# A change to a kernel

A Trainium2 kernel in Tile. Each change is traced through the code before it is run; then its result is given, and at the end why.

## The inputs

From the reference program:

~~~python
D_MODEL = 2048
BATCH = 1
SEQ = 512
DEPTH = 1
DEC_BATCH = 1
DEC_SEQ = 64
PAST_LEN = 1024
CHUNK = 64
MIX_WIDTH = D_MODEL
GLA_WIDTH = MIX_WIDTH // 2
GLA_HEADS = 4
GLA_DV = GLA_WIDTH // GLA_HEADS
GLA_DK = GLA_DV // 2
GLA_GATE_RANK = 16
GLA_GATE_NORM = 16.0
GDN_WIDTH = MIX_WIDTH - GLA_WIDTH
GDN_HEADS = 8
GDN_DV = GDN_WIDTH // GDN_HEADS
GDN_DK = 128
GDN_CONV = 4
GDN_CONV_DIM = 2 * GDN_HEADS * GDN_DK + GDN_WIDTH
D_FF = 5632
FFN_CONV = 3
N_MOD = 6
EPS = 1e-6
IN_SIZES = (GLA_HEADS * GLA_DK, GLA_HEADS * GLA_DK, GLA_WIDTH, GLA_WIDTH, GLA_GATE_RANK,
            GDN_HEADS * GDN_DK, GDN_HEADS * GDN_DK, GDN_WIDTH, GDN_WIDTH, GDN_HEADS, GDN_HEADS)
D_IN = sum(IN_SIZES)
IN_OFFSETS = tuple(int(v) for v in np.cumsum(IN_SIZES)[:-1])
kernel_name = 'hymba_gla_gdn_convglu_adaln_stream'
~~~

The reference program's inputs, by name, type and shape:

~~~text
x_prompt: float32 [1, 512, 2048]
x_sample: float32 [1, 64, 2048]
c_prompt: float32 [1, 2048]
c_sample: float32 [1, 2048]
state_gla: float32 [1, 1, 4, 128, 256]
state_gdn: float32 [1, 1, 8, 128, 128]
state_gdn_conv: float32 [1, 1, 3, 3072]
state_ffn_conv: float32 [1, 1, 2, 5632]
w_ada: float32 [1, 2048, 12288]
b_ada: float32 [1, 12288]
norm1: float32 [1, 2048]
w_in: float32 [1, 2048, 7200]
gla_wg: float32 [1, 16, 512]
gla_bg: float32 [1, 512]
gla_norm: float32 [1, 256]
gdn_conv_w: float32 [1, 4, 3072]
gdn_a_log: float32 [1, 8]
gdn_dt_bias: float32 [1, 8]
gdn_norm: float32 [1, 128]
w_out: float32 [1, 2048, 2048]
norm2: float32 [1, 2048]
w_up: float32 [1, 2048, 11264]
ffn_conv_w: float32 [1, 3, 5632]
ffn_conv_b: float32 [1, 5632]
w_down: float32 [1, 5632, 2048]
final_norm: float32 [2048]
~~~

## The kernel

This version passes the check below. Parts that the changes do not touch are left out, as marked.

~~~python
from contextlib import ExitStack, nullcontext
import numpy as np
import concourse.bass as bass
import concourse.tile as tile
from concourse import mybir
F32 = mybir.dt.float32
F32R = mybir.dt.float32r
I32 = mybir.dt.int32
AF = mybir.ActivationFunctionType
ALU = mybir.AluOpType
PSUM = bass.MemoryType.PSUM
DRAM = bass.MemoryType.DRAM
P = 128
D = 2048
KD = 16
TP, TS = 512, 64
HP, HS, HT = 256, 32, 288
NFF = 44
EPS = 1e-6
HZ, ZS = 290, 258
X_AT = (1, 2, 3, 4, 5)
AHEAD, JOB_AHEAD = 80, 80
JOB_RATE, ADA_RATE = 1.0, 0.72
TICK_US, HOP_US, DMA_US, ISSUE_US = 0.795, 0.25, 2.6, 0.5
ADA_BACKLOG, ADA_CREDIT = 1.0, 200.0
OP_US = {"V": (0.12, 1 / 960.0), "A": (0.10, 1 / 960.0), "G": (0.45, 1 / 400.0)}
ADA_AHEAD = 3
LATE = 3
N_EARLY = 4
N_EXTRA = 24
N_HRAW = 9
N_RAW = 6
# ... lines 33 to 39 stand in the diff
B11, T1, T2, B21, T3, B22, T4 = range(7)
LEVELS = (1, 2, 4, 8, 16, 32, 64)
def _pair_mask(s):
    r = np.arange(P)
    same = (r[:, None] // (2 * s)) == (r[None, :] // (2 * s))
    m = same & ((r[:, None] // s) % 2 == 0)
    return m[:, (r // s) % 2 == 1].astype(np.float32)
def _shape_constants():
    r = np.arange(P)
    bd = (r[:, None] // 64) == (r[None, :] // 64)
# ... lines 50 to 76 left out
class Kern:
    def __init__(self, tc, ctx, i, o):
        self.tc, self.nc, self.ctx, self.i, self.o = tc, tc.nc, ctx, i, o
        self.n = 0
        self.cp = ctx.enter_context(tc.tile_pool(name="cp", bufs=1, side="left"))
# ... lines 82 to 96 left out
    def name(self, s):
        self.n += 1
        return f"{s}_{self.n}"
# ... lines 100 to 107 left out
    def junk(self):
        if not self.scrap:
            self.scrap.append(self.kp.tile([P, P], F32, name="scrap"))
# ... lines 111 to 113 left out
    def rsqrt(self, out, src, n, parts=P):
        self.tv.tensor_scalar_add(out[:parts, :n], src[:parts, :n], EPS)
        self.pool.tensor_tensor(out[:parts, :n], out[:parts, :n], self.mhalf[:parts, :n], op=ALU.pow)
# ... lines 117 to 129 left out
    def gdn(self, qF, kF, x, gain, hcols, gb, s0, s_out, o_put, last_level):
# ... lines 131 to 139 left out
        for b in range(4):
            A.activation(dl[:, b], gb[:, b], AF.Relu, bias=ngcol[:, b:b + 1])
            A.activation(du[:, b], gb[:, b], AF.Relu, bias=gcol[:, b:b + 1], scale=-1.0)
        A.activation(dl, dl, AF.Exp, scale=-1.0)
        A.activation(du, du, AF.Exp, scale=-1.0)
# ... lines 145 to 154 left out
        for b in range(4):
            A.activation(junk, kps[:, b], AF.Square, accum_out=ss[:, b:b + 1])
            A.activation(kT[:, b], kps[:, b], AF.Copy, scale=wk[:, b:b + 1])
        yield from self.until()
        yield from self.rsqrt_steps(kt[:, 0], ss, 4)
        V.tensor_tensor(kt[:, 1], kt[:, 0], kt[:, 0], op=ALU.mult)
        V.tensor_tensor(kt[:, 0], kt[:, 0], beta, op=ALU.mult)
        V.tensor_tensor(kt[:, 2], kt[:, 1], nbe, op=ALU.mult)
        V.tensor_tensor(kt[:, 1], kt[:, 1], nbeta, op=ALU.mult)
        yield from self.until()
        for b in range(4):
            A.activation(dl[:, b], dl[:, b], AF.Copy, scale=kt[:, 1, b:b + 1])
# ... lines 167 to 181 left out
        V.tensor_tensor(a, ps, dl, op=ALU.mult)
# ... lines 183 to 186 left out
        V.tensor_tensor(du, ps, du, op=ALU.mult)
        V.tensor_tensor(qF, qF, gb, op=ALU.mult)
# ... lines 189 to 195 left out
        for s in (16, 32):
# ... lines 197 to 201 left out
            V.tensor_tensor(pm.rearrange("p (b n) -> p b n", b=4), ps[:, :256].rearrange("p (b n) -> p b n", b=4),
                            mask4(c[f"p{s}"]), op=ALU.mult)
# ... lines 204 to 207 left out
            V.tensor_tensor(uh, uh, row4(ps[:, :256], s), op=ALU.add)
            yield from self.hop()
            if s < last_level:
                A.activation(half(t, s, 0), half(self.transpose4(u), s, 0), AF.Copy)
# ... lines 212 to 226 left out
        for b in range(4):
            A.activation(vb[:, b], vps[:, b], AF.Copy, scale=kt[:, 0, b:b + 1])
# ... lines 229 to 231 left out
        for b in range(4):
            parts = [(0, P, st)] if not pair else [(0, 64, s0[2 * b]), (64, P, s0[2 * b + 1])]
            if parts[0][2] is not None:
                ps, r = self.bank(), self.half()
                for lo, hi, s_ in parts:
                    T.matmul(ps[lo:hi, :P], kF[:, b, lo:hi], s_, start=True, stop=True)
                V.scalar_tensor_tensor(r, ps[:, :P], kt[:, 2, b:b + 1], vb[:, b], op0=ALU.mult, op1=ALU.add)
# ... lines 239 to 245 left out
            A.activation(w, ps[:, :P], AF.Copy)
            yield from self.hop()
            for n, (lo, hi, s_) in enumerate(parts):
# ... lines 249 to 253 left out
                else:
                    e = self.g_egs[:, 2 * b + n:2 * b + n + 1] if pair else egl[:, b:b + 1]
                    V.scalar_tensor_tensor(sn, s_, e, ps[:, :P], op0=ALU.mult, op1=ALU.add)
# ... lines 257 to 260 left out
            if parts[0][2] is None:
                T.matmul(ps[:, :P], du[:, b], w, start=True, stop=True)
            else:
                T.matmul(ps[:, :P], du[:, b], w, start=True, stop=False)
                for lo, hi, s_ in parts:
                    T.matmul(ps[lo:hi, :P], qF[:, b, lo:hi], s_, start=False, stop=True)
            A.activation(ops[:, b], ps[:, :P], AF.Copy, scale=rq[:, b:b + 1])
# ... lines 268 to 272 left out
        for b in range(4):
            A.activation(junk, ops[:, b], AF.Square, scale=float(P) ** -0.5, accum_out=ss[:, b:b + 1])
        yield from self.until()
        yield from self.rsqrt_steps(rr, ss, 4)
        for b in range(4):
            A.activation(ops[:, b], ops[:, b], AF.Copy, scale=rr[:, b:b + 1])
        yield from self.hop()
        fps = self.transpose4(ops)
        A.activation(kF, fps, AF.Copy, scale=gain)
        yield from self.until()
        yield from self.wait_for(x, "gate")
        V.tensor_tensor(kF, kF, x["gate"](), op=ALU.mult)
        yield from self.hop()
        o_put(kF)
    def charge(self, key, n, extra=0.0):
        base, per = OP_US[key]
        start = max(self.free[key], self.now + HOP_US, self.chain or 0.0)
        self.free[key] = end = start + base + per * n + extra
        if self.chain is not None:
            self.chain = end
# ... lines 293 to 300 left out
    def wait_for(self, x, name):
        while name not in x or self.now < x[name, "at"]:
# ... lines 303 to 305 left out
    def timed(self, f, *a):
        old, self.chain = self.chain, self.now
        r = f(*a)
        end, self.chain = self.chain + HOP_US, old
        return r, end
# ... lines 311 to 314 left out
    def until(self):
        while self.now < self.chain + HOP_US:
# ... lines 317 to 322 left out
    def inverse16(self, a, work):
# ... lines 324 to 339 left out
        for i in range(1, 15):
            rest = slice(i + 1, 16)
            sh = [32, 15 - i, i]
            G.tensor_tensor(xt[:, rest, :i], xx[:, rest, i:i + 1].to_broadcast(sh), xx[:, i:i + 1, :i].to_broadcast(sh), op=ALU.mult)
            G.tensor_tensor(xx[:, rest, :i], xx[:, rest, :i], xt[:, rest, :i], op=ALU.add)
# ... lines 345 to 357 left out
        for w, x in enumerate((t, u)):
            self.tv.tensor_tensor(x.rearrange("p b (n j) -> p b n j", n=8), cm[:, w].unsqueeze(2).to_broadcast(sh),
                                    c["bd16"].rearrange("p (n j) -> p n j", n=8).unsqueeze(1).to_broadcast(sh), op=ALU.mult)
        yield from self.hop()
        return u, t
    def gla(self, nb, qF, kF, g, x, s0, s_out, o_put):
# ... lines 364 to 374 left out
        V.tensor_tensor(at, ps, self.bc4(c["ident"], nb), op=ALU.mult)
        yield
        for s in LEVELS:
            if pair and s == 64:
                continue
# ... lines 380 to 384 left out
            V.tensor_tensor(ev[:, :, 0], ref, gv[:, :, 0], op=ALU.subtract)
            V.tensor_tensor(ev[:, :, 1], gv[:, :, 1], ref, op=ALU.subtract)
            A.activation(e, e, AF.Exp, scale=1.0 / 16.0)
# ... lines 388 to 391 left out
            V.tensor_tensor(qc.rearrange("p (n s) -> p n s", s=s), qv[:, :, 1], ev[:, :, 1], op=ALU.mult)
            kv = kF.rearrange("p b t -> p (b t)").rearrange("p (n h s) -> p n h s", h=2, s=s)
            V.tensor_tensor(ev[:, :, 0], kv[:, :, 0], ev[:, :, 0], op=ALU.mult)
# ... lines 395 to 404 left out
        A.activation(qd, g, AF.Exp, scale=1.0 / 16.0)
        yield from self.until()
        V.tensor_tensor(qd, qd, qF, op=ALU.mult)
# ... lines 408 to 411 left out
        V.tensor_tensor(kd.rearrange("p (n s) -> p n s", s=seg),
                        gs[:, :, seg - 1:seg].to_broadcast([P, nseg, seg]), gs, op=ALU.subtract)
        yield from self.until()
        A.activation(kd, kd, AF.Exp, scale=1.0 / 16.0)
        yield from self.until()
        kd3 = kd.rearrange("p (b t) -> p b t", b=nb)
        V.tensor_tensor(kd3, kd3, kF, op=ALU.mult)
        egl = self.small(4)
        A.activation(egl[:, :nseg].unsqueeze(2), gs[:, :, seg - 1:seg], AF.Exp, scale=1.0 / 16.0)
        kT = self.m()[:, :w].rearrange("p (b t) -> p b t", b=nb)
        yield from self.hop()
        A.activation(kT, self.transpose4(kd3, nb), AF.Copy)
# ... lines 424 to 427 left out
        ons = [self.m()[:, :512].rearrange("p (b t) -> p b t", b=2) for _ in range(nb // 2)]
        st = None
        for b in range(nb):
            if b % 2 == 0:
                ops = self.bank().rearrange("p (b t) -> p b t", b=2)
            parts = [(0, P, st)] if not pair else [(0, 64, s0[2 * b]), (64, P, s0[2 * b + 1])]
            first = parts[0][2] is None
            T.matmul(ops[:, b % 2], at[:, b], vT[b], start=True, stop=first)
            if not first:
                for lo, hi, s_ in parts:
                    T.matmul(ops[lo:hi, b % 2], qd[:, b, lo:hi], s_, start=False, stop=True)
            for n, (lo, hi, s_) in enumerate(parts):
# ... lines 440 to 444 left out
                else:
                    sc = 2 * b + n if pair else b
                    V.scalar_tensor_tensor(sn, s_, egl[:, sc:sc + 1], ps[:, :256], op0=ALU.mult, op1=ALU.add)
# ... lines 448 to 451 left out
            A.activation(junk, ops[:, b % 2], AF.Square, scale=1.0 / 16.0, accum_out=ss[:, b:b + 1])
            if b % 2 == 1:
                yield from self.until()
                yield from self.rsqrt_steps(rr[:, b - 1:b + 1], ss[:, b - 1:b + 1], 2)
                V.tensor_tensor(ons[b // 2], ops, self.col4(rr[:, b - 1:b + 1], 256), op=ALU.mult)
# ... lines 457 to 459 left out
        for f in range(2):
# ... lines 461 to 463 left out
            A.activation((qd, kd3)[f], ps[:, :w].rearrange("p (b t) -> p b t", b=nb), AF.Copy, scale=self.vec("gla_norm", f))
            yield
        yield from self.until()
        for f in range(2):
            dst = (qd, kd3)[f]
            yield from self.wait_for(x, f"gate{f}")
            V.tensor_tensor(dst, dst, x[f"gate{f}"](), op=ALU.mult)
# ... lines 471 to 473 left out
    def later(self, at, f):
        self.due.append((at, f))
    def run_due(self):
        while self.due and self.due[0][0] <= self.now:
            self.due.pop(0)[1]()
    def fewer(self, n):
        while sum(j[0].__name__ == "gdn" for j in self.jobs) > n:
            yield WAIT
    def start(self, gen, at=0.0):
        self.jobs.append([gen, max(at, self.now)])
    def spawn(self, gen):
        self.tasks.append([gen, self.now])
        self.run_tasks(self.tasks[-1:])
    def run_tasks(self, tasks):
        for j in tasks:
            self.chain = j[1]
            done = next(j[0], self) is self
            j[1], self.chain = self.chain, None
            if done:
                self.tasks.remove(j)
    def tick(self):
# ... lines 495 to 498 left out
        while self.at_job >= 1:
# ... lines 500 to 502 left out
        while self.at_ada >= 1 and self.free["V"] - self.now < ADA_BACKLOG:
            r = next(self.ada, self)
# ... lines 505 to 507 left out
    def job_step(self):
        for j in list(self.jobs):
            self.chain = j[1]
            r = next(j[0], self)
# ... lines 512 to 516 left out
    def drain(self):
        while self.jobs or self.tasks:
# ... lines 519 to 522 left out
    def mm6(self, ps, wh, wl, act, start, stop, halves=((0, HT), (1, HT)), bank=None):
# ... lines 524 to 527 left out
                T.matmul(ps[:, h if bank is None else bank, :n], wh, x[:, h, :n], start=f, stop=False)
        for h, n in halves:
            T.matmul(ps[:, h if bank is None else bank, :n], wl, ah[:, h, :n], start=False, stop=stop)
    def gemm(self, ps, src, acts, order=None, tick=lambda: None):
        n, i = len(acts), 0
        for k0 in order or range(0, n, 8):
            k1 = min(n, k0 + 8)
            wh, wl = self.wtile(src(k0, k1))
            for k in range(k0, k1):
                self.mm6(ps, wh[:, k - k0], wl[:, k - k0], acts[k], i == 0, i == n - 1)
                tick()
# ... lines 539 to 553 stand in the diff
        return hh, hl
    def hslot(self, tag, shape):
        return self.hp.tile(shape, F32, tag=tag, name=self.name("hs"))
    def load_vectors(self):
        nc, i = self.nc, self.i
        rows = lambda a: a.rearrange("(n p) -> n p", p=P)
        rows2 = lambda a: a.rearrange("i (n p) -> i n p", p=P).rearrange("i n p -> (i n) p")
        groups = [
            [("c0", rows(i["c_prompt"][0]), 16), ("c1", rows(i["c_sample"][0]), 16)],
            [("b_ada", rows(i["b_ada"][0]), 96), ("norm1", rows(i["norm1"][0]), 16), ("norm2", rows(i["norm2"][0]), 16)],
# ... lines 564 to 595 left out
    def split(self, pool, src, tag, w, bufs, raw=None):
# ... lines 597 to 602 left out
        with self.tc.high_priority(offset=AHEAD):
            nc.sync.dma_start(raw[:, :n_].rearrange("p (k n) -> p k n", k=k), src)
            self.ta.activation(hi[:, :n_], raw[:, :n_], AF.Copy)
            self.tv.tensor_tensor(lo[:, :n_], raw[:, :n_], hi[:, :n_].bitcast(F32), op=ALU.subtract)
# ... lines 607 to 609 left out
    def head(self, pool):
        nc, i = self.nc, self.i
        V, A, T = nc.vector, nc.scalar, nc.tensor
        xT = pool.tile([P, KD, 2, HT], F32, tag="xT", bufs=1, name="xT")
        places = [f"h{c}{k}" for k in range(15, 4, -1) for c in "hl"]
# ... lines 615 to 617 left out
        def x_load(b):
            n = P if b < 4 else TS
            xt[b] = [slot() for _ in range(4)]
            for q in range(4):
                f = slice(q * 512, (q + 1) * 512)
                nc.sync.dma_start(xt[b][q][:n], i["x_prompt"][0, b * P:(b + 1) * P, f] if b < 4 else i["x_sample"][0, :, f])
        def x_square(b):
            n = P if b < 4 else TS
            ms[b] = pool.tile([P, 8], F32, tag="ms4", bufs=2, name=self.name("ms4"))
            for q in range(4):
                A.activation(junk[:n], xt[b][q][:n], AF.Square, scale=float(D) ** -0.5, accum_out=ms[b][:n, q:q + 1])
                squared.append(last())
        def x_norm(b):
            n, m = P if b < 4 else TS, ms[b]
            V.tensor_reduce(m[:n, 4:5], m[:n, 0:4], axis=mybir.AxisListType.X, op=ALU.add)
# ... lines 633 to 637 left out
        def x_turn(b, middle):
            n = P if b < 4 else TS
            per = 4 if b < 4 else 8
            for k0 in range(0, KD, per):
# ... lines 642 to 647 left out
                put = (lambda o, x: A.activation(o, x, AF.Copy)) if even else V.tensor_copy
                ahead = 4 * b + (8 if k0 // per < 2 else 10)
                with self.tc.issue_after(squared[min(len(squared), ahead) - 1]):
                    if b < 4:
                        put(xT[:, k0:k0 + per, b // 2, (b % 2) * P:(b % 2 + 1) * P], ps.rearrange("p (k t) -> p k t", k=per))
                    else:
                        for h in range(2):
                            put(xT[:, k0:k0 + per, h, HP:HT], ps.rearrange("p (k h t) -> p k h t", k=per, h=2)[:, :, h])
# ... lines 656 to 672 left out
        self.mod = self.cp.tile([P, 6, KD, 2], F32, name="mod")
        s1 = self.cp.tile([P, KD, 2], F32, name="s1")
        hraw = self.hraw = lambda: pool.tile([P, 1024], F32, tag="hraw", bufs=N_HRAW, name=self.name("hraw"))
        todo = [(g, mi, k0) for g in range(len(GROUPS)) for mi in (1, 0) for k0 in range(0, KD, 4)]
        got = {}
        per_tile = lambda g: 4 if GROUPS[g][1] == 2 else 2
        def ada_ahead(n):
            for j in range(len(got), min(n, len(todo))):
                g, mi, k0 = todo[j]
                (m0, nm), per = GROUPS[g], per_tile(g)
                c0, w = mi * D + m0 * P, nm * P
                got[j] = [hraw()[:, :per * w].rearrange("p (k n) -> p k n", k=per) for _ in range(4 // per)]
# ... lines 685 to 687 left out
        def ada_fill():
            while len(got) < len(todo):
# ... lines 690 to 696 left out
        def modulation(g):
            (m0, nm), per = GROUPS[g], per_tile(g)
            w = nm * P
            for n in range(8 * g, 8 * g + 8):
                _, mi, k0 = todo[n]
# ... lines 702 to 705 left out
                    with self.tc.issue_after(last) if k == 0 else nullcontext():
                        T.matmul(ps[32 * k:32 * k + 32, :w], cs[:, k0 + k], got[n][k // per][:, k % per], start=(k0 == 0), stop=(k0 == KD - 4))
                    last = nc.cur_bb.bb.instructions[-1]
                summed[:] = [last]
                got[n] = None
                ada_fill()
                if k0 + 4 < KD:
                    yield
                    continue
                rw = pool.tile([P, 512], F32, tag="rw", bufs=1, name=self.name("rw"))
# ... lines 716 to 721 stand in the diff
                self.put_mod(mi, m0, m, nm)
                if mi == 1:
                    self.scale_mod(s1, 1, "norm1", m0, nm)
        pairs = [(g, e) for g in range(len(GROUPS)) for e in range(0, len(EARLY), 2)]
        self.h, raws = [], {}
        def w_ahead(n):
# ... lines 728 to 733 stand in the diff
        x_load(4)
        ada_ahead(4)
        v_load(1)
        ada_ahead(7)
        w_ahead(1)
        nar = self.narrow_load(*GROUPS[0])
        x_square(0)
        x_norm(0)
        x_scale(0)
        x_square(1)
        for b in range(5):
            if b < 4:
                x_norm(b + 1)
            if b < 3:
                x_square(b + 2)
            x_turn(b, (lambda b=b: x_scale(b + 1)) if b < 4 else None)
            if b > 0:
# ... lines 751 to 756 stand in the diff
        late = [lambda g=g: v_turn(g) for g in range(2, 7)]
# ... lines 758 to 768 stand in the diff
            mods = iter(()) if end else modulation(g + 1)
            units = nm * len(EARLY)
            done = stepped = 0
            def product(e, j, k):
# ... lines 773 to 781 stand in the diff
                if e == 0:
                    for k in ks:
                        if k == len(self.h):
                            make(k)
                        self.mm_narrow(k, nar[:, k - m0])
                        for j in range(2):
                            product(e, j, k)
                        if k == ks[1]:
                            w_ahead(3 * g + 3)
                    if end:
                        raw = self.xr()
                        self.ps_nar = raw[:, :2 * HT].rearrange("p (h t) -> p h t", h=2)
                        V.tensor_copy(self.ps_nar[:64], ps_nar[:64, :, :HT])
                    for j in range(2):
                        self.sum_early(j, g, ps[j], accs[j])
                    continue
                for j in range(2):
                    if e == 4 and not end and j == 0:
                        nar = self.narrow_split(pool, self.narrow_load(*GROUPS[g + 1]))
                    for k in ks:
                        if e == 4 and not end and j == 1 and k - m0 < 2:
                            make(len(self.h))
# ... lines 804 to 810 stand in the diff
                    self.sum_early(e + j, g, ps[j], accs[e + j])
            if g == 0:
                v_load(6)
            for _ in mods:
                pass
    def pair_load(self, offs, k0, n):
        raw, w = self.raw(), n * P
        for e, off in enumerate(offs):
            self.nc.sync.dma_start(raw[:, e * w:(e + 1) * w].rearrange("p (k n) -> p k n", k=n), self.w_in(off)(k0, k0 + n))
        return raw
    def pair_split(self, raw, n):
        nc, w = self.nc, n * P
        hi, lo = [self.wq.tile([P, 1024], F32R, tag="w" + c, bufs=3, name=self.name("w" + c))[:, :2 * w] for c in "hl"]
        with self.tc.high_priority(offset=AHEAD):
            nc.scalar.activation(hi, raw[:, :2 * w], AF.Copy)
            nc.vector.tensor_tensor(lo, raw[:, :2 * w], hi.bitcast(F32), op=ALU.subtract)
        return [[x[:, e * w:(e + 1) * w].rearrange("p (k n) -> p k n", k=n) for x in (hi, lo)] for e in range(2)]
    def sum_early(self, e, g, ps, acc):
        nc = self.nc
        name, _, h = EARLY[e]
        sc = Q_SCALE if name == "aq" else 1.0
        if g == 0:
            nc.scalar.activation(acc, ps[:, :, :HT], AF.Copy, scale=sc)
            return
        out = acc
        if g == len(GROUPS) - 1 and name == "q":
            out = self.ps_q0 = self.xr()[:, :2 * HT].rearrange("p (h t) -> p h t", h=2)
        nc.vector.scalar_tensor_tensor(out, ps[:, :, :HT], sc, acc, op0=ALU.mult, op1=ALU.add)
        if g == len(GROUPS) - 1 and name != "q":
            nc.sync.dma_start(self.halves(self.early[name, h]), acc[:, :, :HP])
            nc.sync.dma_start(self.halves(self.sd[name][:, h * TS:(h + 1) * TS]), acc[:, :, HP:])
    def put_mod(self, mi, k0, m, n=4):
        self.nc.vector.tensor_tensor(
            self.mod[:, mi, k0:k0 + n], m,
            self.vec("b_ada", mi * KD + k0, n).unsqueeze(2).to_broadcast([P, n, 2]), op=ALU.add)
    def scale_mod(self, out, mi, norm, k0, n=4):
        self.nc.vector.scalar_tensor_tensor(
            out[:, k0:k0 + n], self.mod[:, mi, k0:k0 + n], 1.0,
            self.vec(norm, k0, n).unsqueeze(2).to_broadcast([P, n, 2]), op0=ALU.add, op1=ALU.mult)
# ... lines 850 to 854 left out
    def pause(self, at):
        while self.now < at:
            yield WAIT
    def ada_sum(self, blk, acc):
# ... lines 859 to 866 left out
        _, at = self.timed(self.ta.activation, rows, ps[:, :256], AF.Copy)
# ... lines 868 to 871 left out
    def ada_blocks(self, blocks, accs):
# ... lines 873 to 875 left out
        for n, (blk, k0) in enumerate(todo):
            while len(got) < min(len(todo), n + 1 + (1 if self.ending else ADA_AHEAD)):
                j = len(got)
                own = lambda: self.ap.tile([P, 1024], F32, tag="aw", bufs=2, name=self.name("aw"))
                got.append(self.ada_load(*todo[j], self.xr if j % 2 and not self.ending else own))
# ... lines 881 to 885 left out
            for k in range(2):
                for s in range(2):
# ... lines 888 to 890 left out
                    else:
                        V.scalar_tensor_tensor(acc[s], w[:, k], col, acc[s], op0=ALU.mult, op1=ALU.add)
# ... lines 893 to 905 left out
    def narrow_split(self, pool, src):
# ... lines 907 to 909 left out
        nc.scalar.activation(s[:, :, 0:32], r, AF.Copy)
        nc.vector.tensor_tensor(s[:, :, 32:64], r, s[:, :, 0:32].bitcast(F32), op=ALU.subtract)
        return s
    def mm_narrow(self, k, w):
        T = self.nc.tensor
        for n, x in enumerate(self.h[k]):
            for h in range(2):
                T.matmul(self.ps_nar[:NW, h, :HT], w, x[:, h], start=(k == 0 and n == 0), stop=(k == KD - 1 and n == 1))
    def narrow(self, pool):
# ... lines 919 to 921 left out
        V.tensor_copy(na[:, :TP].rearrange("p (h t) -> p h t", h=2), self.ps_nar[:64, :, :HP])
        V.tensor_copy(na[:, TP:].rearrange("p (h t) -> p h t", h=2), self.ps_nar[:64, :, HP:HT])
# ... lines 924 to 944 left out
        A.activation(beta, br, AF.Exp, scale=-1.0)
# ... lines 946 to 948 left out
        V.tensor_tensor(ar, ar, dt, op=ALU.add)
        A.activation(y, ar, AF.Abs)
        A.activation(y, y, AF.Exp, scale=-1.0)
# ... lines 952 to 954 left out
        V.tensor_scalar(w, w, -1.0, 1e-30, op0=ALU.add, op1=ALU.max)
        V.reciprocal(w, w)
        V.tensor_tensor(w, w, y, op=ALU.mult)
        V.tensor_tensor(ln, ln, w, op=ALU.mult)
        V.scalar_tensor_tensor(ln, ar, 0.0, ln, op0=ALU.max, op1=ALU.add)
        V.scalar_tensor_tensor(ln, ln, -1.0, al, op0=ALU.mult, op1=ALU.mult)
# ... lines 961 to 979 left out
        V.tensor_tensor(self.g_wk[:, :32], last[:, :32], cum[:, :32], op=ALU.subtract)
        V.tensor_tensor(self.g_wk[:64, 32:36], last[:64, 36:40], cum[:64, 32:36], op=ALU.subtract)
        V.tensor_tensor(self.g_wk[64:, 32:36], last[64:, 32:36], cum[64:, 32:36], op=ALU.subtract)
        A.activation(self.g_wk, self.g_wk, AF.Exp)
        A.activation(self.g_nbe, cum, AF.Exp)
        V.scalar_tensor_tensor(self.g_nbe, self.g_nbe, -1.0, beta, op0=ALU.mult, op1=ALU.mult)
# ... lines 986 to 1006 left out
    def gdn_conv(self, ps, t, dst, name, h, done):
# ... lines 1008 to 1010 left out
        A.activation(cb[:, 3:515].rearrange("p (h t) -> p h t", h=2), ps[:, :, :HP], AF.Copy)
        V.tensor_copy(cb[:, 518:582].rearrange("p (h t) -> p h t", h=2), ps[:, :, HP:HT])
        V.tensor_copy(cb[:, 515:518], self.vmap["st_conv"].rearrange("p (i t) -> p t i", i=3)[:, t])
        A.activation(acc[:, :579], cb[:, 0:579], AF.Copy, scale=self.vec("gdn_conv_w", t))
        yield from self.until()
        for j in range(1, 4):
            V.scalar_tensor_tensor(acc[:, :579], cb[:, j:j + 579], self.vec("gdn_conv_w", 24 * j + t), acc[:, :579],
                                   op0=ALU.mult, op1=ALU.add)
        end = self.chain
        V.tensor_copy(self.cs[:, :, :, t], cb[:, 512:646].rearrange("p (s c) -> p s c", s=2)[:, :, 0:3])
        self.chain = end
        yield from self.until()
        A.activation(dst, acc[:, 0:512], AF.Silu)
        end = self.chain
        self.put_s(name, h, lambda s: A.activation(s, acc[:, 515:579], AF.Silu))
        done(end + HOP_US)
    def put_o(self, k, t):
        self.nc.sync.dma_start(self.od[k][:, :, :HP], t.rearrange("p b t -> p (b t)").rearrange("p (h t) -> p h t", h=2))
    def put_os(self, ks, t):
        for n, k in enumerate(ks):
            self.nc.sync.dma_start(self.od[k][:, :, HP:HT], t[:, n].rearrange("p (h t) -> p h t", h=2))
    def halves(self, ap):
        return ap.rearrange("p (h t) -> p h t", h=2)
    def gdn_heads(self):
# ... lines 1035 to 1042 left out
        def qk(h):
# ... lines 1044 to 1049 left out
            self.start(self.gdn(q, k, x, self.vec("gdn_norm", 0), slice(4 * h, 4 * h + 4),
# ... lines 1051 to 1053 left out
        def vg(h, x):
# ... lines 1055 to 1057 left out
            _, at = self.timed(A.activation, self.halves(gt), ps[:, :, :HP], AF.Silu)
            self.put_s("g", h, lambda t: A.activation(self.halves(t), ps[:, :, HP:HT], AF.Silu))
# ... lines 1060 to 1063 left out
        for h in range(8):
            if h < 7:
                xs.append(qk(h + 1))
# ... lines 1067 to 1074 left out
    def gdn_samples(self):
# ... lines 1076 to 1084 left out
        yield from self.gdn(q, k, x,
                          self.vec("gdn_norm", 0), slice(32, 36), self.decays(self.gd[32:36]), _States(self, "state_gdn", P),
# ... lines 1087 to 1104 left out
    def gla_gate(self, h, g, done):
# ... lines 1106 to 1108 left out
        parts = ((g, y, 0, TP, P), (gss, ys, TP, TS, TS))
        pss = [self.bank() for _ in parts]
        for ps, (z, t, c0, n, seg) in zip(pss, parts):
            T.matmul(ps[:, :n], self.wg[:, h * P:(h + 1) * P], self.na[:, c0:c0 + n], start=True, stop=True)
        for ps, (z, t, c0, n, seg) in zip(pss, parts):
            V.tensor_scalar_add(z, ps[:, :n], self.vec("gla_bg", h))
        yield from self.until()
        for z, t, c0, n, seg in parts:
            A.activation(t, z, AF.Abs)
        for z, t, c0, n, seg in parts:
            A.activation(t, t, AF.Exp, scale=-1.0)
        for z, t, c0, n, seg in parts:
            A.activation(t, t, AF.Ln, bias=one[:, 0:1])
        self.slower("A", 2.6)
        yield from self.until()
        for z, t, c0, n, seg in parts:
            V.scalar_tensor_tensor(t, z, 0.0, t, op0=ALU.min, op1=ALU.subtract)
            scan = lambda out, b: V.tensor_tensor_scan(out, one[:, :seg], t[:, b:b + seg], 0.0, op0=ALU.mult, op1=ALU.add)
# ... lines 1127 to 1131 left out
        done(self.chain + HOP_US)
    def gla_heads(self):
# ... lines 1134 to 1136 left out
        for h in range(4):
            self.ending = h == 3
            qk, x = [], {}
            for name, off, sc in (("aq", OFF_AQ, Q_SCALE), ("ak", OFF_AK, 1.0)):
                if (name, h) in self.early:
                    t = self.m("qkv")
                    self.nc.sync.dma_start(t, self.early[name, h])
                    qk.append(b4(t))
                    continue
                ps = self.in_tile(off + h * P)
                t = self.m("qkv")
                A.activation(self.halves(t), ps[:, :, :HP], AF.Copy, scale=sc)
                self.put_s(name, h, lambda t: A.activation(self.halves(t), ps[:, :, HP:HT], AF.Copy, scale=sc))
                qk.append(b4(t))
# ... lines 1151 to 1157 left out
            vT = [self.m().rearrange("p (b t) -> p b t", b=2) for _ in range(2)]
            for f in range(2):
                ps = self.in_tile(OFF_AV + h * 256 + f * P)
                t = self.m("qkv")
                _, at = self.timed(A.activation, self.halves(t), ps[:, :, :HP], AF.Copy)
                self.put_s(f"av{f}", h, lambda t: A.activation(self.halves(t), ps[:, :, HP:HT], AF.Copy))
                def turn(t=t, f=f, vT=vT, x=x, h=h):
                    tp = self.transpose4(b4(t))
                    for b in range(2):
                        _, at = self.timed(A.activation, vT[b][:, :, f * P:(f + 1) * P], tp[:, 2 * b:2 * b + 2], AF.Copy)
# ... lines 1168 to 1172 left out
            for f in range(2):
                ps = self.in_tile(OFF_AR + h * 256 + f * P, (8, 0) if h == 3 and f == 1 else None)
                gt = self.m("gt")
                _, at = self.timed(A.activation, self.halves(gt), ps[:, :, :HP], AF.Silu)
                self.put_s(f"ar{f}", h, lambda t: A.activation(self.halves(t), ps[:, :, HP:HT], AF.Silu))
# ... lines 1178 to 1180 left out
    def residual(self, ps, x1, gain):
        for c, z, q in ((slice(0, HP), slice(0, HP), 0), (slice(HP, HT), slice(ZS, HZ), 1)):
            self.tv.scalar_tensor_tensor(x1[:, :, z], ps[:, :, c], gain[:, q:q + 1], x1[:, :, z],
                                                op0=ALU.mult, op1=ALU.add)
    def load_o(self, k, place):
        nc = self.nc
        raw = (self.xr, self.raw)[k % 2]()
        r = raw[:, :2 * HT].rearrange("p (h t) -> p h t", h=2)
        nc.sync.dma_start(r, self.od[k])
        hh, hl = place()
        nc.scalar.activation(hh, r, AF.Copy)
        nc.vector.tensor_tensor(hl, r, hh.bitcast(F32), op=ALU.subtract)
        return hh, hl
# ... lines 1194 to 1196 left out
    def x_tile(self, m):
# ... lines 1198 to 1200 left out
        n = slice(m * P, (m + 1) * P)
        nc.sync.dma_start(raw[:, :512].rearrange("p (b t) -> p b t", b=4), i["x_prompt"][0, :, n].rearrange("(b p) n -> p b n", p=P))
        nc.sync.dma_start(raw[:TS, 512:512 + P], i["x_sample"][0, :, n])
        nc.gpsimd.memset(t[:, :, HP:ZS], 0.0)
        ps = self.transpose4(raw[:, :512].rearrange("p (b t) -> p b t", b=4))
        nc.scalar.activation(t[:, :, :HP], ps.rearrange("p (h b) t -> p h (b t)", h=2), AF.Copy)
        ps = self.bank()
        nc.tensor.transpose(ps[:, :TS], raw[:TS, 512:512 + P], self.c["ident"][:TS, :TS])
        nc.scalar.activation(t[:, :, ZS:], self.halves(ps[:, :TS]), AF.Copy)
        return t
    def x_place(self, m):
        return self.hp, f"h{'hl'[m % 2]}{m // 2}"
# ... lines 1213 to 1220 left out
    def norm_tile(self, m, first):
        nc = self.nc
        A, x = nc.scalar, self.x1[m]
        if first:
            A.activation(self.sq, x, AF.Square)
        else:
            t = self.xr()[:, :2 * HZ].rearrange("p (h t) -> p h t", h=2)
            A.activation(t, x, AF.Square)
            nc.vector.tensor_tensor(self.sq, self.sq, t, op=ALU.add)
        nc.sync.dma_start(self.xd[m], x)
        for c, q in ((slice(0, HP), 0), (slice(ZS, HZ), 1)):
            A.activation(x[:, :, c], x[:, :, c], AF.Copy, scale=self.s2[:, m, q:q + 1])
        nc.gpsimd.tensor_copy(x[:, 0, HP:ZS], self.mod[:, 3, m])
    def parts(self, j):
# ... lines 1235 to 1241 left out
    def split_z(self, hi, lo, src):
        self.nc.scalar.activation(hi, src, AF.Copy)
        self.nc.vector.tensor_tensor(lo, src, hi.bitcast(F32), op=ALU.subtract)
    def pair_early(self, j):
        V = self.nc.vector
        b11, b12, b21, b22 = self.parts(j)
        self.put(B11, j, b11)
        V.tensor_tensor(b11, b12, b11, op=ALU.subtract)
        self.put(T1, j, b11)
        t = self.xr()[:, :HZ]
        V.tensor_tensor(t, b22, b12, op=ALU.subtract)
        V.tensor_tensor(b12, b22, b11, op=ALU.subtract)
# ... lines 1254 to 1256 left out
        V.tensor_tensor(b21, b21, b12, op=ALU.subtract)
# ... lines 1258 to 1260 left out
    def pair_begin(self, j):
        V = self.nc.vector
        b11, b12, b21, b22 = self.parts(j)
        self.put(B11, j, b11)
        V.tensor_tensor(b11, b12, b11, op=ALU.subtract)
        V.tensor_tensor(b12, b22, b12, op=ALU.subtract)
    def pair_late(self, c, j):
        V = self.nc.vector
        t1, t3, b21, b22 = self.parts(j)
        if c == T2:
# ... lines 1271 to 1273 left out
            V.tensor_tensor(t2, b22, t1, op=ALU.subtract)
# ... lines 1275 to 1277 left out
        elif c == B21:
            self.put(B21, j, b21)
            V.tensor_tensor(self.t2s[j], b21, self.t2s[j], op=ALU.subtract)
# ... lines 1281 to 1288 left out
    def norm_end(self):
# ... lines 1290 to 1297 left out
        V.tensor_scalar(rs[:w, :5], ps[:w, :5], 1.0 / D, EPS, op0=ALU.mult, op1=ALU.add)
        nc.gpsimd.tensor_tensor(rs[:w, :5], rs[:w, :5], self.mhalf[:w, :5], op=ALU.pow)
        dg = self.ub.tile([P, 5, w], F32, tag="ca", name=self.name("dg"))
        V.tensor_tensor(dg[:w], self.c["ident"][:w, :w].unsqueeze(1).to_broadcast([w, 5, w]),
                        rs[:w, :5].unsqueeze(2).to_broadcast([w, 5, w]), op=ALU.mult)
        rb = self.rb = self.sq
        dv = dg.rearrange("p b t -> p (b t)")
        for h in range(2):
            ps = self.bank()
            T.matmul(ps[:, :HZ], self.c["ones"][:w], dv[:w, h * HZ:(h + 1) * HZ], start=True, stop=True)
            A.activation(rb[:, h], ps[:, :HZ], AF.Copy)
        nc.gpsimd.memset(rb[:, :, HP:ZS], 1.0)
# ... lines 1310 to 1317 left out
    def up_split(self, src):
        hi, lo = [self.wq.tile([P, 1024], F32R, tag="w" + c, bufs=3, name=self.name("w" + c))
                  .rearrange("p (k n) -> p k n", k=NPAIR) for c in "hl"]
        self.nc.scalar.activation(hi, src, AF.Copy)
        self.nc.vector.tensor_tensor(lo, src, hi.bitcast(F32), op=ALU.subtract)
# ... lines 1323 to 1326 left out
    def up_first(self, t):
        s1 = self.a[t, "s1"] = self.up_s(1)
        self.nc.vector.tensor_tensor(s1, self.a[t, "a21"], self.a[t, "a22"], op=ALU.add)
    def up_prep(self, t, c):
# ... lines 1331 to 1336 left out
        elif c == 1:
            w = self.up_split(g("s1"))
            s2 = a[t, "s2"] = self.up_s(2)
            with self.tc.issue_after(self.split_of):
                V.tensor_tensor(s2, g("s1"), g("a11"), op=ALU.subtract)
# ... lines 1342 to 1347 left out
        elif c == 4:
            V.tensor_tensor(g("a21"), g("a11"), g("a21"), op=ALU.subtract)
# ... lines 1350 to 1352 left out
        elif c == 5:
            V.tensor_tensor(g("s2"), g("a12"), g("s2"), op=ALU.subtract)
# ... lines 1355 to 1358 left out
    def up_product(self, t, c):
        if c == 0:
            self.banks = [self.bank()[:, :HZ] for _ in range(3)]
        T, (wh, wl) = self.nc.tensor, self.a.pop((t, "w", c))
        ps = self.banks[(0, 2, 1, 0, 1, 2, 1)[c]]
        for j in range(NPAIR):
            hi, lo, _ = self.combos[c, j]
# ... lines 1366 to 1368 left out
    def up_out(self, t, c):
# ... lines 1370 to 1372 left out
        tmp = lambda n: self.ub.tile([P, HZ], F32, tag=n, name=self.name(n))
        if c == 0:
            self.p1 = tmp("p1")
            A.activation(self.p1, x, AF.Copy)
        elif c == 1:
            self.r = tmp("r")
            V.tensor_tensor(self.r, z, self.p1, op=ALU.add)
        elif c == 2:
            self.g = self.ub.tile([P, 2, HZ], F32, tag="g", name=self.name("g"))
            V.tensor_tensor(self.g[:, 1], y, self.p1, op=ALU.add)
        elif c == 3:
            V.tensor_tensor(self.g[:, 0], x, self.rb[:, 0], op=ALU.mult)
        elif c == 4:
            self.v = self.v_tile()
            V.tensor_tensor(self.v[:, 1], y, self.r, op=ALU.add)
        elif c == 5:
            V.tensor_tensor(self.g[:, 1], z, self.g[:, 1], op=ALU.add)
            V.tensor_tensor(self.g[:, 1], self.g[:, 1], self.rb[:, 1], op=ALU.mult)
            self.up_gate(t, self.g)
        else:
            v = self.v
            V.tensor_tensor(v[:, 0], y, self.p1, op=ALU.add)
            V.tensor_tensor(v, v, self.rb, op=ALU.mult)
    def up_gate(self, t, g):
        A, G, fs, cb = self.nc.scalar, self.nc.gpsimd, self.fs, self.cb
        A.activation(self.halves(cb[:, 2:514]), g[:, :, :HP], AF.Identity, bias=g[:, 0, HP:HP + 1])
        A.activation(self.halves(cb[:, 516:580]), g[:, :, ZS:], AF.Identity, bias=g[:, 0, HP + 1:ZS])
        self.ca = self.ub.tile([P, 2 * HZ], F32, tag="ca", name=self.name("ca"))
        A.activation(self.ca[:, :578], cb[:, :578], AF.Copy, scale=self.vec("ffn_conv_w", t))
# ... lines 1402 to 1405 left out
    def up_conv(self, t, ca):
        V, A, cb = self.nc.vector, self.nc.scalar, self.cb
        for j, w in ((1, self.vec("ffn_conv_w", NFF + t)), (2, self.vec("ffn_conv_w2", t))):
            V.scalar_tensor_tensor(ca[:, :578], cb[:, j:j + 578], w, ca[:, :578], op0=ALU.mult, op1=ALU.add)
# ... lines 1410 to 1446 left out
    def acts(self, g):
        nc, out = self.nc, []
        places = self.sets[g % 2]
        for n in range(4):
            raw, hh, hl = [self.slot(places[3 * n + i], (F32, F32R, F32R)[i], HT) for i in range(3)]
# ... lines 1452 to 1483 left out
    def final(self, acts, free):
# ... lines 1485 to 1489 left out
        late = []
# ... lines 1491 to 1566 left out
def layer_kernel(tc, i, o):
    nc = tc.nc
    with ExitStack() as ctx:
# ... lines 1570 to 1584 left out
        with ExitStack() as early:
# ... lines 1586 to 1620 left out
            own, late = z[:N_EXTRA - 16], z[N_EXTRA - 16:]
# ... lines 1622 to 1703 left out
    def tile(self, shape, dt, tag, name):
        return self.p.tile(shape, dt, tag=tag, bufs=self.BUFS[tag], name=name)
# ... lines 1706 to 1729 left out
~~~

## The check

Each version is built for the chip and then run in the instruction-level simulator with its race detector on. The run must end, and the outputs must be finite and agree with the reference within bounds. A version can fail by a data race, a semaphore race, a deadlock, NaN or inf, wrong values, a read of memory that it has not written, or a refusal by the build. The simulator fills memory that was never written with NaN and refuses most reads of bytes that still belong to an earlier tile. Tile gives a tile its slot at its first write; tiles of one tag take their slots in the order in which the code first writes them, while other ready work may be reordered; a deadlock over slots is found when the kernel is built.

## Change 1, to the kernel above

~~~diff
--- before.py
+++ after.py
@@ -33,7 +33,7 @@
 NW = 66
 OFF_AQ, OFF_AK, OFF_AV, OFF_AR, OFF_ALR = 0, 512, 1024, 2048, 3072
 OFF_BQ, OFF_BK, OFF_BV, OFF_BG, OFF_BB = 3088, 4112, 5136, 6160, 7184
-GROUPS = ((0, 2), (2, 3), (5, 4), (9, 4), (13, 3))
+GROUPS = ((0, 2), (2, 2), (4, 3), (7, 4), (11, 3), (14, 2))
 EARLY = (("q", OFF_BQ, 0), ("aq", OFF_AQ, 0), ("ak", OFF_AK, 0), ("aq", OFF_AQ, 1), ("ak", OFF_AK, 1), ("aq", OFF_AQ, 2))
 Q_SCALE = float(P) ** -0.5
 NPAIR = KD // 2
@@ -539,15 +539,21 @@
                 i += 1
     def pgt(self):
         return self.pg.tile([P, 2, 512], F32, tag="g", name=self.name("g"))
-    def split_mod(self, x, s, b, hh, hl, tmp, other=False):
+    def scale_x(self, x, s, tmp, other=False):
         nc = self.nc
         for c, q in ((slice(0, HP), 0), (slice(HP, HT), 1)):
             if other:
-                nc.scalar.activation(tmp[:, :, c], x[:, :, c], AF.Identity, bias=b[:, q:q + 1], scale=s[:, q:q + 1])
-                continue
-            nc.vector.tensor_scalar(tmp[:, :, c], x[:, :, c], s[:, q:q + 1], b[:, q:q + 1], op0=ALU.mult, op1=ALU.add)
-        nc.scalar.activation(hh, tmp, AF.Copy)
-        nc.vector.tensor_tensor(hl, tmp, hh.bitcast(F32), op=ALU.subtract)
+                nc.scalar.activation(tmp[:, :, c], x[:, :, c], AF.Copy, scale=s[:, q:q + 1])
+            else:
+                nc.vector.tensor_scalar_mul(tmp[:, :, c], x[:, :, c], s[:, q:q + 1])
+    def shift_x(self, b, hh, hl, tmp):
+        nc = self.nc
+        parts = ((slice(0, HP), 0), (slice(HP, HT), 1))
+        for c, q in parts:
+            nc.scalar.activation(hh[:, :, c], tmp[:, :, c], AF.Identity, bias=b[:, q:q + 1])
+        for c, q in parts:
+            nc.vector.scalar_tensor_tensor(hl[:, :, c], tmp[:, :, c], b[:, q:q + 1], hh[:, :, c].bitcast(F32),
+                                           op0=ALU.add, op1=ALU.subtract)
     def htiles(self, k, w=HT):
         hh = self.hp.tile([P, 2, w], F32R, tag=f"hh{k}", name=self.name("hh"))
         hl = self.hp.tile([P, 2, w], F32R, tag=f"hl{k}", name=self.name("hl"))
@@ -716,6 +722,7 @@
                 V.tensor_copy(rw[:, :w], ps[:, :w])
                 if g > 0:
                     yield
+                    yield
                 pc = self.transpose4(rw[:, :w].rearrange("p (b t) -> p b t", b=nm), nm)
                 m = pool.tile([P, 4, 2], F32, tag="msum", bufs=2, name=self.name("msum"))[:, :nm]
                 V.tensor_reduce(m, pc.rearrange("p b (j q) -> p b q j", j=4)[:, :, 0:2], axis=mybir.AxisListType.X, op=ALU.add)
@@ -728,6 +735,16 @@
             for j in range(len(raws), min(n, len(pairs))):
                 g, e = pairs[j]
                 raws[j] = self.pair_load([off + h * P for _, off, h in EARLY[e:e + 2]], *GROUPS[g]), GROUPS[g][1]
+        scaled = {}
+        def scale(k):
+            if k not in scaled:
+                tmp = scaled[k] = pool.tile([P, 2, HT], F32, tag="tmp", bufs=2, name=self.name("tmp"))
+                self.scale_x(xT[:, k], s1[:, k], tmp, k in (1, 3))
+        def make(k):
+            hh, hl = self.htiles(k)
+            scale(k)
+            self.shift_x(self.mod[:, 0, k], hh, hl, scaled[k])
+            self.h.append((hh, hl))
         first, summed = modulation(0), []
         ada_ahead(2)
         x_load(3)
@@ -751,6 +768,10 @@
                 next(first)
             if b == 3:
                 v_turn(1)
+        for _ in range(3):
+            next(first, None)
+        for k in range(2):
+            scale(k)
         for _ in first:
             pass
         nar = self.narrow_split(pool, nar)
@@ -758,11 +779,6 @@
         w_ahead(2)
         ps_nar = self.ps_nar = self.pm.tile([P, 2, 512], F32, tag="nar", bufs=1, name="ps_nar")
         accs = [pool.tile([P, 2, HT], F32, tag=f"acc{e}", bufs=1, name=f"acc{e}") for e in range(len(EARLY))]
-        def make(k):
-            hh, hl = self.htiles(k)
-            tmp = pool.tile([P, 2, HT], F32, tag="tmp", bufs=2, name=self.name("tmp"))
-            self.split_mod(xT[:, k], s1[:, k], self.mod[:, 0, k], hh, hl, tmp, k in (1, 3))
-            self.h.append((hh, hl))
         for g, (m0, nm) in enumerate(GROUPS):
             ks = range(m0, m0 + nm)
             end = g == len(GROUPS) - 1
@@ -773,9 +789,12 @@
                 nonlocal done, stepped
                 self.mm6(ps[j], w[j][0][:, k - m0], w[j][1][:, k - m0], self.h[k], k == m0, k == ks[-1])
                 done += 1
-                while stepped < 10 and stepped * (units - nm) < 10 * done:
+                while stepped < 12 and (stepped - 2) * (units - nm - 2) < 10 * done:
                     next(mods, None)
                     stepped += 1
+                    if stepped == 7 and not end:
+                        for i in range(2):
+                            scale(m0 + nm + i)
             for e in range(0, len(EARLY), 2):
                 w = self.pair_split(*raws[3 * g + e // 2])
                 ps = [self.pgt() for _ in range(2)]
@@ -804,7 +823,7 @@
                         product(e, j, k)
                         if g == 0 and e == 4:
                             v_load(2 + 2 * j + k)
-                        if g == 1 and e == 2 and late:
+                        if g > 0 and e == 2 and late:
                             late.pop(0)()
                         if k == ks[1] and j == 0:
                             w_ahead(3 * g + e // 2 + 3)
~~~

### Trace

1. The hunks in order.
 - `GROUPS`: five groups of sizes 2,3,4,4,3 become six of 2,2,3,4,3,2. This touches `todo`, `pairs`, `per_tile`, `hraw` tiles, `raws`, `nar` and the starts `m0`.
 - `split_mod` is replaced by `scale_x` (x·s into `tmp`) and `shift_x` (`hh` = tmp+b, `hl` = tmp+b−hh).
 - `modulation`: a second `yield` between the copy to `rw` and the transpose, for g > 0.
 - `scaled`, `scale`, `make`: tag "tmp" with 2 buffers is now first written in `scale`.
 - After the x loop: three `next(first, None)` calls, then `scale(0)` and `scale(1)`.
 - The old `make` is removed.
 - `product`: the step limit goes from 10 to 12 with a new formula, and `scale` of the next two tiles is called at `stepped == 7`.
 - `late`: popped for every g > 0 at e == 2.

2. Coverage by `GROUPS`. Starts are 0,2,4,7,11,14 and the ends are 2,4,7,11,14,16, so every k from 0 to 15 occurs once. For nm = 2, w = 256 and per = 4 fill 1024 columns of `hraw`. For nm = 3, 2·384 = 768. For nm = 4, 2·512 = 1024. The modulation matmul is at most 512 columns, one bank. `todo` has 6·8 = 48 entries, and `range(8 * g, 8 * g + 8)` ends at 47. `pairs` has 18 entries, and the largest index is 3·5+2 = 17. A pair tile uses at most 2·4·128 = 1024 columns. These indices close.

3. Are pair weights loaded before `pair_split(*raws[3 * g + e // 2])`? At group g, e = 0, k == ks[1] gives `w_ahead(3g+3)`. e = 2 gives `w_ahead(3g+4)` and e = 4 gives `w_ahead(3g+5)`, so indices up to 3g+4 exist when group g+1 reads 3g+3. Every group has at least two members, so `ks[1]` exists, and in the last group `min(n, len(pairs))` caps the request at 18. Closed.

4. Yields of `modulation` for g > 0. Calls 1 to 3 end at k0 = 0, 4, 8. Call 4 does k0 = 12 and the copy to `rw`, then stops at the first yield. Call 5 stops at the second. Call 6 transposes, runs `put_mod` and `scale_mod(s1, ...)` for mi = 1, then does mi = 0, k0 = 0. Calls 7 and 8 end at k0 = 4, 8. Call 9 copies, call 10 is the second yield, and call 11 writes `mod[:, 0]` and ends. So `s1` exists after call 6 and the shift after call 11. `rw` has one buffer, and its mi = 1 reader is issued in call 6, before the next write in call 9.

5. Does `scale` at `stepped == 7` follow call 6? `next(mods, None)` precedes `stepped += 1`, so seven calls have been made. `s1` of the next group is written. Its indices are m0+nm and m0+nm+1, and every next group has at least two members. Closed.

6. Is call 11 made before `make(len(self.h))` at e == 4, j == 1? There `done` is units − nm. With U = units − nm − 2, the loop runs while (stepped−2)·U < 10·done. At done = U it reaches stepped = 12, two products before that point. For nm = 2, U = 8: done = 1 gives 4 steps, 2 gives 5, 3 gives 6, 4 gives 7, and 8 gives 12, while the make comes at done = 10. For nm = 3, U = 13 and the make is at 15. For nm = 4, U = 18 and the make is at 20. All 11 needed calls have been made.

7. Can three `tmp` tiles be live with two slots? A third live tile, written ahead of the shift that frees a slot, could stall a queue.
 - g = 0: `scale(0)` and `scale(1)` are early. `make(0)` and `make(1)` come in e = 0, and `make(1)` precedes done = 3. `scale(2)`, `scale(3)` come at done = 4, so both slots' readers are already issued.
 - g = 1: h already has 4 entries, so e = 0 makes none. `scale(4)`, `scale(5)` come at done = 4, after `make(2)`, `make(3)`.
 - g = 2, nm = 3: `make(6)` comes before done = 5. stepped reaches 7 when 4·13 = 52 < 10·done, at done = 6. `scale(7)`, `scale(8)` follow `make(6)`.
 - g = 3, nm = 4: `make(9)`, `make(10)` come before done = 5 and done = 7. 4·18 = 72 needs done = 8. `scale(11)`, `scale(12)` follow.
 - g = 4: `make(13)` is before done = 5 and `scale(14)`, `scale(15)` are at done = 6.
 - g = 5: `not end` prevents a scale, and both h tiles were made in g = 4.
 At e = 4 each pair of makes uses exactly the two scaled tiles. The first makes in e = 0 (6, 9, 10, 13) scale for themselves with both slots already read out. First-write order equals reader order, so no slot cycle appears.

8. Group 0 before the loop. Its generator has 3 + 3 yields. The x loop calls `next(first)` for b = 1 to 4. Call 4 runs `put_mod` and `scale_mod` for mi = 1, as no extra yield applies at g = 0. The three new calls are 5, 6 and 7, and call 7 finishes the generator; `None` absorbs its end. `scale(0)` and `scale(1)` then read `s1[:, 0:2]` and `xT`, whose last `x_turn` is b = 4, already issued. `scaled`, `scale` and `make` are bound before any call. Closed.

9. Operands. `AF.Copy` with a `[P,1]` scale is a form the kernel already uses, as in `scale=kt[:, 1, b:b + 1]`, and `AF.Identity` with a bias pointer is in `up_gate`. The Trainium skill's page ScalarE: Activation LUTs gives func(scale·in + bias) with per-partition pointers. The vector operation computes (tmp + b) − hh from two SBUF tensors, both starting at partition 0, so the quadrant hang of the skill's VectorE page has no case here. `hh[:, :, c].bitcast(F32)` matches the form `s[:, :, 0:32].bitcast(F32)`. Output in F32R from the vector engine is already done by the subtracts. The slices 0:256 and 256:288 cover all of `HT` in `hh` and `hl`.

10. Arithmetic. The old value is x·s + b; the new value is the same with one rounding after the product. Both `hh` and `hl` start from the same `tmp + b`, so hh + hl still carries it to about fp32 accuracy. k = 1 and 3 differ only in the engine that multiplies. No value error.

11. `late` has five entries. g = 1, e = 2 now makes 2·2 = 4 pops, and the old `g == 1` test would have left one behind. With `g > 0` the fifth, `v_turn(6)`, runs at g = 2, e = 2. `v_load(6)` was issued at the end of g = 0, so data is requested before the turn. In g ≥ 1 the loop needs `b_ada` and `norm1`, which stand in vector group 1, turned by `v_turn(1)` at b == 3. Whether the tile of `v_load(6)` shares a slot with `h5` or `h6`, now written before that turn, stands in lines left out. No printed line shows such a sharing.

12. Accumulation. `start` at k == m0 and `stop` at ks[-1] hold for every size. `sum_early` writes `acc` at g == 0, adds afterwards, and finalises by `len(GROUPS) - 1`. `mm_narrow` runs once per k in e == 0, starts at k = 0 and stops at k = 15, with `nar[:, k - m0]` renewed at e == 4 of the group before. `ada_fill` is mostly left out; its callers use `per_tile`, which handles the new sizes.

13. Weighing. No fault follows from the printed lines. The riskiest new access is the write of `tmp` in `scale` ahead of its shift. It is closed by `stepped == 7` falling at done = 4, 4, 6, 8, 6, always after the last `make` of the group's own tiles. The second risk, reading `mod[:, 0]` too early, is closed by the twelve steps being spent at done = U. What remains is the slot held longer for `v_turn(6)`, in lines left out. The forecast is that the version passes.

Verdict before the run: it passes the check (chance of passing: 85 in 100).

### Result

The version passed the check. It also gave the right result on a Trainium2 chip.

## Why change 1 passed

A near version read memory that it had not written, or went out of bounds:

~~~text
RuntimeError: Attempt to read data for sbuf tensor cols_195 (id: 19) accessed memory that's uninitialized
~~~

From that version to this one:

~~~diff
--- before.py
+++ after.py
@@ -824,5 +824,5 @@
                         if g == 0 and e == 4:
                             v_load(2 + 2 * j + k)
-                        if g == 1 and e == 2 and late:
+                        if g > 0 and e == 2 and late:
                             late.pop(0)()
                         if k == ks[1] and j == 0:
~~~

The easiest place to break is the column work drained from `late`. The list `late = [lambda g=g: v_turn(g) for g in range(2, 7)]` holds five calls. They are popped one per product at `e == 2`, which gives 2·nm chances in a group.

In the passing kernel, group 1 was `(2, 3)`: six chances for five calls, so `if g == 1 and e == 2 and late` was enough. `GROUPS` now makes group 1 `(2, 2)`, with four chances. `v_turn(2)` to `v_turn(5)` run there and `v_turn(6)` is left over. With `g > 0` it runs at the first product of `e == 2` in group 2, after `v_load(6)` was issued at the end of group 0.

The near version kept `g == 1`. Its message, an uninitialized read of sbuf tensor `cols_195`, fits the one call that never ran. That `cols_195` is the column tile of `v_turn(6)` is likely, since the lines that name it are left out. The rule, that a read of unwritten memory can be refused, comes from the check and the message.

The other new risks close in the code. `s1` for the next group exists after six `next(mods, None)` calls, and `scale` comes after the seventh. `mod[:, 0]` is complete after call 11, and all twelve calls are spent before the `make` at `e == 4`.

The trace in hindsight. The forecast was right. Step 11 decided it: 2·2 = 4 pops against five entries, with the fifth run at g = 2. Recounts agree: 48 `todo` entries and 18 pairs; 11 calls to end `modulation` for g > 0; U = 8, 13, 18 with `make` at done = 10, 15, 20; `scale` at done = 4, 4, 6, 8, 6. Step 11 left open whether `v_load(6)` shares a slot with tiles now written before its turn; the result shows no harm from it in this version. Step 12 rested on left-out lines for `ada_fill`, and the pass closes that too. Step 13 ranked the `tmp` slots first, an early read of `mod[:, 0]` second and the late `v_turn(6)` last, while the near version's run shows that the late pop was the live hazard.

To carry over. When a group size changes, recount every side list that is drained once per product in a fixed group: the number of chances, here 2·nm, must still cover its entries, or the guard must let later groups finish it.
